# A change to a kernel

A Trainium2 kernel in raw Bass. Each change is traced through the code before it is run; then its result is given, and at the end why.

## The inputs

From the reference program:

~~~python
D_MODEL = 1024
BATCH = 1
SEQ = 128
DEPTH = 2
DEC_BATCH = 1
DEC_SEQ = 512
PAST_LEN = 128
GRID_W = 64
HEAD_DIM = 64
H_A = 4
H_B = 8
H_C = 8
KV_C = 2
NA_KH = 8
NA_KW = 16
ROPE_THETA = 10000.0
N_EXPERTS = 16
N_GROUPS = 4
EXPERTS_PER_GROUP = N_EXPERTS // N_GROUPS
TOP_K = 2
D_EXPERT = 256
Q_BLOCK = 128
N_BRANCH = 3
BRANCH_W = H_B * HEAD_DIM
LN_EPS = 1e-5
RMS_EPS = 1e-6
IN_SPLITS = (2 * H_A * HEAD_DIM, 2 * H_A * HEAD_DIM, H_A * 2 * HEAD_DIM,
             H_B * HEAD_DIM, H_B * HEAD_DIM, H_B * HEAD_DIM,
             H_C * HEAD_DIM, KV_C * HEAD_DIM, KV_C * HEAD_DIM)
V_PIECES = (2, 5, 8)
kernel_name = 'hybrid_diffusion_parallel_mixer_step'
~~~

The reference program's inputs, by name, type and shape:

~~~text
x_prompt: float32 [1, 128, 1024]
x_sample: float32 [1, 512, 1024]
c: float32 [1, 1024]
cache_a_k: float32 [1, 2, 128, 2, 4, 64]
cache_a_v: float32 [1, 2, 128, 4, 128]
cache_b_k: float32 [1, 2, 128, 8, 64]
cache_b_v: float32 [1, 2, 128, 8, 64]
cache_c_k: float32 [1, 2, 128, 2, 64]
cache_c_v: float32 [1, 2, 128, 2, 64]
c_ctx: float32 [1024]
w_mod: float32 [2, 1024, 6144]
b_mod: float32 [2, 6144]
w_in: float32 [2, 1024, 3840]
w_gate: float32 [2, 1024, 3072]
b_gate: float32 [2, 3072]
lam: float32 [2, 4, 64]
a_subln: float32 [2, 128]
rpb: float32 [2, 8, 15, 31]
c_qnorm: float32 [2, 64]
c_knorm: float32 [2, 64]
w_br: float32 [2, 3, 512, 1024]
w_o: float32 [2, 1024, 1024]
ln_g: float32 [2, 2, 1024]
ln_b: float32 [2, 2, 1024]
w_router: float32 [1024, 16]
router_bias: float32 [16]
moe_w1: float32 [2, 16, 1024, 256]
moe_w3: float32 [2, 16, 1024, 256]
moe_w2: float32 [2, 16, 256, 1024]
~~~

## The kernel

This version passes the check below. Parts that the changes do not touch are left out, as marked.

~~~python
import math
import numpy as np
import concourse.bass as bass
from concourse import mybir
from contextlib import ExitStack
D = 1024
KB = D // 128
DEPTH = 2
LAT = 4
NT = LAT + 1
CTX = LAT
TOK = NT * 128
# ... lines 13 to 16 left out
GRID_W, ROWS, NA_KW = 64, 8, 16
GW = GRID_W // LAT
LN_EPS, RMS_EPS = 1e-5, 1e-6
ALPHA = (2.0 * DEPTH) ** 0.25
SLOTS = 6
STRIPS = 4
ITEMS = 17
SLOT_COUNT = ITEMS + 1
TAIL_FILL = (8, 0, 8)
FILL = (
    ((0, 6, 0),) + 6 * ((0, 4, 3),) + 4 * ((0, 4, 2),) + 6 * ((0, 4, 3),) + ((0, 6, 0),),
    ((4, 6, 0),) + 16 * ((0, 4, 3),) + ((0, 6, 0),),
    ((0, 4, 0),) + 8 * ((0, 3, 4), (0, 3, 3)) + ((0, 4, 0),),
)
# ... lines 31 to 37 stand in the diff
MOD_ORDER = ((2, 6, 0), (0, 0, 8))
MOD_SUMS = ((4, 1), (5, 3))
PROJECT_SLOTS = (0, 1, 2, 3, 4, 5) + 3 * (2, 3) + (0, 1) + 4 * (2, 3)
def wall_order():
    order = [("mod", g, k) for g in range(MOD_GROUPS) for k in range(KB)]
    for c in range(8):
        order += [("in", c, 0)] + [("in", c, 1)] * (c < 7)
    for br in range(3):
        order += [("gate", br, q) for q in range(4)]
        order += [("br", br, mg) for mg in range(2)]
    order += [("o", n, h) for n in range(2) for h in range(2)]
    for e in range(NE):
        order += [("w1", e), ("w3", e), ("w2", e)]
    return order
WALL = wall_order()
MOE0 = WALL.index(("w1", 0))
BLOCKS = TOK // 128
EXTRA = (2 * TOK - 1) // 128
NB = NE + 1
def mods_behind(n):
    return [(g, k) for g in (1, 2) for k in range(sum(MOD_ORDER[g - 1][:n]), sum(MOD_ORDER[g - 1][:n + 1]))]
def stream(layer):
    order = []
    if layer == 0:
        order += [(0, ("mod", 0, k)) for k in range(KB)]
    for br in range(3):
        for n, c in enumerate(CHUNKS[br]):
# ... lines 65 to 75 stand in the diff
STREAM = [stream(layer) for layer in range(DEPTH)]
PRELOADED = 3
FIRST_B = [p.index((layer, ("in", CHUNKS[1][0], 0))) for layer, p in enumerate(STREAM)]
SKIPPED = len(PROJECT_SLOTS) - 2
OFFSET = [(len(STREAM[0]) - SKIPPED) * layer % SLOTS for layer in range(DEPTH)]
def slot_of(layer, i):
    j = i - FIRST_B[layer]
    if j >= len(PROJECT_SLOTS):
        i -= SKIPPED
    elif j >= 0:
# ... lines 86 to 92 stand in the diff
def held_by(layer, i):
    return max([j for j in range(i) if slot_of(layer, j) == slot_of(layer, i)], default=None)
def loads_by(layer, i):
    first = PRELOADED if layer else 0
    return len([j for j in range(first, i + 1) if slot_of(layer, j) == slot_of(layer, i)])
NEAR = 256
NEAR_FROM = (0, 64, 192, 256)
NEAR_COLUMN = (16, 8, 8, 0)
BETWEEN = 6
# ... lines 102 to 113 left out
def lat(i):
    return divmod(i - 1, 4)
# ... lines 116 to 121 left out
def build_kernel(nc, A, OUT):
# ... lines 123 to 132 left out
    with ctx:
        ring = sb("ring", [128, SLOTS, PIECE])
# ... lines 135 to 141 left out
        cs = sb("cs", [128, KB, 32])
# ... lines 143 to 171 left out
        R = sb("R", [128, 27136])
        def area(start, size):
            return R[:, start:start + size]
# ... lines 175 to 177 left out
        P = area(8704, 2560).rearrange("p (s a k) -> p s a k", s=2, a=2)
        oT = area(11264, 2560).rearrange("p (b t) -> p b t", b=4)
        PT = area(13824, 1280).rearrange("p (a k) -> p a k", a=2)
        MB = area(15104, 2560).rearrange("p (s k) -> p s k", s=2)
        WB = area(18176, 768).rearrange("p (s r u) -> p s r u", s=2, r=ROWS)
        SG = area(18944, 5120).rearrange("p (m t) -> p m t", m=KB)
        tok = area(24064, 1024).rearrange("p (s k) -> p s k", s=2)
        tmpA, tmpB = area(25088, 512), area(25600, 512)
        VB = [area(25088, 512), area(25600, 512), area(17664, 512)]
# ... lines 187 to 192 stand in the diff
        gain_sin = area(11776, 512).rearrange("p (w t d) -> p w t d", w=2, t=LAT)
        cexp = area(18176, KB * 32).rearrange("p (k n) -> p k n", k=KB)
        lnst = area(26112, 16 * NT).rearrange("p (t a) -> p t a", t=NT)
        x = area(18944, 5120).rearrange("p (t n) -> p t n", t=NT)
        rows = area(0, 8192).rearrange("p (a n) -> p a n", a=8)
        G1 = area(8192, 2048).rearrange("p (v n) -> p v n", v=2)
        yg = area(10240, 512)
        h2 = area(13824, 2048).rearrange("p (s n) -> p s n", s=2)
        SH = area(15872, 2048).rearrange("p (v n) -> p v n", v=2)
# ... lines 202 to 229 left out
        ps = ctx.enter_context(nc.psum_tensor("ps", [128, 8, 512], f32))
# ... lines 231 to 242 left out
        full = [sem(f"piece_loaded_{s}") for s in range(SLOTS)]
        freed, v_freed = sem("pieces_used_by_pe"), sem("pieces_used_by_dve")
# ... lines 245 to 251 left out
        x_out, new_k_out, new_v_out = sem("x_stored"), sem("new_k_stored"), sem("new_v_stored")
        pe_mod, pe_ext = sem("mod_rows_summed"), sem("mod_columns_turned")
# ... lines 254 to 266 left out
        v_chain = sem("dve_chain")
        a_mod, a_hT, a_copy, a_qk = sem("mod_rows_kept"), sem("hT_ready"), sem("unit_copied"), sem("qk_kept")
# ... lines 269 to 282 left out
        v_sq, v_z, v_G, v_ln = sem("squares_summed"), sem("z_ready"), sem("gate_rows_kept"), sem("x_normed")
# ... lines 284 to 296 left out
        class Chain:
            def __init__(self, eng):
                self.eng, self.n = eng, {}
            def step(self, ins, s, wait=True):
                ins.then_inc(s, 1)
                self.n[s.num] = self.n.get(s.num, 0) + 1
                if wait:
                    self.eng.wait_ge(s, self.n[s.num])
# ... lines 305 to 307 left out
        def bank_of(i):
            return (i - PU.index((PU[i][0], CHUNKS[PU[i][0]][0], 0)) + 2) % 4
        def out_bank(i):
            return (i + 2) % 4
        QU = [i for i, (br, c, t) in enumerate(PU) if CHUNK_TYPE[c] != "v" and not turned(c)]
        def by_dve(c, t):
            return c in (6, 7) or (c in (0, 1) and t < LAT)
        DU = [i for i, (br, c, t) in enumerate(PU) if by_dve(c, t)]
        AU = [i for i, (br, c, t) in enumerate(PU) if not by_dve(c, t) or c in (6, 7)]
# ... lines 317 to 319 left out
        NEW_K = [i for i, (br, c, t) in enumerate(PU) if t == CTX and CHUNK_TYPE[c] in ("k", "kv") and not turned(c)]
        def item(br, i):
            return ITEMS * br + i
# ... lines 323 to 326 left out
        def moved(br, i):
            return {0: 1, 1: 2 + i, 2: ITEMS + 2}[br]
        PTC = []
        for br in range(3):
            for s in range(1, SLOT_COUNT + 2):
                if s <= ITEMS:
# ... lines 333 to 335 left out
        ptc_at = {k: n for n, k in enumerate(PTC)}
# ... lines 337 to 383 left out
        def mod_strips(k, bank, w, first):
            for j in range(STRIPS):
                ins = first if j < STRIPS - 1 else nc.tensor.matmul
                last = ins(ps[32 * j:32 * j + 32, bank, :], cs[:, k, :], w[:, 512 * j:512 * j + 512], start=k == 0, stop=k == KB - 1)
            return last
        def mod_turn(out):
            for b in range(4):
                last = nc.tensor.matmul(out[:, 8 * b:8 * b + 8], modraw[:, 128 * b:128 * b + 128], sel[:], start=True, stop=True)
            return last
# ... lines 393 to 432 left out
        def context_flags(ch, e):
            for v, op in enumerate((ALU.is_ge, ALU.is_lt)):
# ... lines 435 to 437 left out
        for layer in range(DEPTH):
            pieces, n_pieces = STREAM[layer], len(STREAM[layer])
            last_layer = layer + 1 == DEPTH
            tail_slots = [slot_of(layer, i) for i in range(n_pieces - 3, n_pieces)]
            with nc.Block() as block:
                @block.sync
                def _(sp):
                    if layer == 0:
                        sp.dma_start(cs[:], A["cs"]).then_inc(cs_in, 16)
                        sp.dma_start(sel[:], A["sel"]).then_inc(sel_in, 16)
                    def slot_free(i):
                        j = held_by(layer, i)
                        if j is not None:
                            by_dve, count = taken_by(layer, j)
                            sp.wait_ge(v_freed if by_dve else freed, count)
                    def load(i, lay, at):
                        s = slot_of(layer, i)
                        sp.dma_start(ring[:, s, :], A["wall"][lay, at]).then_inc(full[s], 16)
# ... lines 456 to 458 left out
                    for i in range(PRELOADED if layer else 0, n_pieces - 3):
                        slot_free(i)
                        lay, what = pieces[i]
                        load(i, lay, WALL.index(what))
                    sp.wait_ge(v_ov, 1)
                    first = sp.value_load(ovi[0:1, 0:1], min_val=0, max_val=3 * (NE - 1))
                    for n, i in enumerate(range(n_pieces - 3, n_pieces)):
                        slot_free(i)
                        load(i, layer, first + (MOE0 + n))
                    if last_layer:
                        sp.dma_start(rowsF[:], A["last_rows"]).then_inc(last_rows_in, 16)
                    if not last_layer:
                        for n in range(PRELOADED):
                            slot_free(n_pieces + n)
                            lay, what = STREAM[layer + 1][n]
                            load(n_pieces + n, lay, WALL.index(what))
                    last = n_pieces + (0 if last_layer else PRELOADED)
                    for i in range(last - SLOTS, last):
                        sp.wait_ge(full[slot_of(layer, i)], 16 * loads_by(layer, i))
                @block.gpsimd
                def _(pool):
                    ch = Chain(pool)
                    if layer == 0:
                        ch.step(nc.gpsimd.memset(half[:], -0.5), g_half)
                        pool.wait_ge(pe_mod, 1)
# ... lines 484 to 503 left out
                    for br in range(3):
                        ns, vw = (4, 512) if br < 2 else (2, 128)
                        if br:
                            pool.wait_ge(pe_pv, ITEMS * br)
# ... lines 508 to 522 left out
                        for c in CHUNKS[br]:
# ... lines 524 to 528 left out
                            i = PU.index((br, c, CTX))
                            typ = CHUNK_TYPE[c]
                            if typ == "k" and turned(c):
                                pool.wait_ge(a_copy, AU.index(PU.index((br, c, units(c) - 1))) + 1)
                                pool.dma_start(OUT["bk"][layer].rearrange("p (b t) -> p b t", b=4), KT[:, :, LTOK:TOK]).then_inc(new_k_out, 16)
                                pool.wait_ge(new_k_out, 16 * (br + 1))
                            elif typ in ("k", "kv"):
                                q = QU.index(i)
                                if i in DU:
                                    pool.wait_ge(v_unit, DU.index(i) + 1)
                                else:
                                    pool.wait_ge(a_copy, AU.index(i) + 1)
                                if typ == "k":
                                    pool.dma_start(OUT["ak"][layer], tok[:, q % 2, 0:512]).then_inc(new_k_out, 16)
                                else:
                                    pool.dma_start(OUT["ck"][layer].rearrange("t (h d) -> t h d", h=2),
                                                   tok[:, q % 2, 0:256].rearrange("p (h a d) -> p h a d", h=2, a=2)[:, :, 0, :]).then_inc(new_k_out, 16)
                                pool.wait_ge(new_k_out, 16 * (br + 1))
                            if typ in ("v", "kv"):
                                pool.wait_ge(a_copy, AU.index(i) + 1)
# ... lines 549 to 554 left out
                        if br == 1:
                            for b in range(1, 4):
                                for g in range(LAT):
                                    masked_bias(b, g)
                                if b < 3:
                                    load_bias(b + 1)
                    pool.wait_ge(pe_pv, 3 * ITEMS)
                    pool.dma_start(rows[:], A["rows"][layer]).then_inc(rows_in, 16)
                    pool.wait_ge(mrow_out, 16 * 2 * STRIPS)
                    def spread(dst, q, s):
# ... lines 565 to 570 stand in the diff
                        pool.wait_ge(v_z, 3 * KB)
                        pool.dma_start(par[:], A["par"][layer + 1]).then_inc(next_par_in, 16)
                    for t in range(NT):
                        pool.wait_ge(v_lnv, (NT if layer else 0) + t + 1)
                        ch.step(nc.gpsimd.tensor_tensor(lnst[:, t, 15:16], small[:, 32 + t:33 + t], half[:, 0:1], ALU.pow), g_rs)
                    def gather(e, s):
                        pool.indirect_dma_start(out=xg[:, s, :], out_offset=None, in_=A["h_rows"],
                                                in_offset=bass.IndirectOffsetOnAxis(ap=idx[:, e:e + 1], axis=0)).then_inc(xg_in[s], 16)
                    pool.wait_ge(h_out[0], 16 * ((NT + 1) // 2))
                    pool.wait_ge(h_out[1], 16 * (NT // 2))
# ... lines 581 to 609 left out
                    if not last_layer:
# ... lines 611 to 616 left out
                def _(pe):
                    piece, owed, waited = [0], [0], set()
                    by_pe = [i for i in range(n_pieces) if not summed_by_dve(layer, i)]
                    def take(kind, j=0):
                        i = by_pe[piece[0] + j]
                        assert pieces[i][1][0] == kind, (pieces[i], kind)
                        if i not in waited and i >= (PRELOADED if layer else 0):
                            waited.add(i)
                            pe.wait_ge(full[slot_of(layer, i)], 16 * loads_by(layer, i))
                        return ring[:, slot_of(layer, i), :]
# ... lines 627 to 629 left out
                    def mm(out, w, m, start, stop, frees=True, **kw):
                        ins = nc.tensor.matmul(out, w, m, start=start, stop=stop, **kw)
                        if frees and owed[0]:
                            owed[0] -= 1
                            ins.then_inc(freed, 1)
                        return ins
                    n_mod = [0]
                    def mod_piece(k, bank):
                        if k == 0 and n_mod[0]:
                            pe.wait_ge(a_mod, n_mod[0])
                        w = take("mod")
                        last = mod_strips(k, bank, w, mm)
                        if k == KB - 1:
# ... lines 643 to 655 stand in the diff
                    def transpose_x(t, bank):
                        if layer == 0:
                            pe.wait_ge(xt_in[t], 16)
                            if t >= 2:
                                pe.wait_ge(a_raw, t - 1)
                        else:
                            pe.wait_ge(a_n, t + 1)
                            if t:
                                pe.wait_ge(a_hT, KB // 2 * t)
# ... lines 665 to 670 left out
                    if layer == 0:
# ... lines 672 to 676 left out
                        for k in range(KB):
                            mod_piece(k, 6)
                            if k < 3:
                                transpose_x(k + 2, 4 * (k % 2))
                        pe.wait_ge(a_mod, 1)
                        mod_turn(ps[:, 7, :]).then_inc(pe_ext, 1)
                        pe.wait_ge(a_raw, NT)
                    def transpose_unit(q):
                        br, c, t = PU[QU[q]]
                        if QU[q] in DU:
                            pe.wait_ge(v_unit, DU.index(QU[q]) + 1)
                        else:
                            pe.wait_ge(a_copy, AU.index(QU[q]) + 1)
# ... lines 690 to 695 left out
                    def project(br):
                        for n, c in enumerate(CHUNKS[br]):
                            if layer and br == 0 and n == 0:
                                transpose_x(0, 4)
                            for t in range(units(c)):
                                i = PU.index((br, c, t))
                                if br and (n, t) == (0, 2):
                                    pe.wait_ge(v_z, KB * br)
                                if i >= 4:
                                    if i - 4 in AU:
                                        pe.wait_ge(a_copy, AU.index(i - 4) + 1)
                                    else:
                                        pe.wait_ge(v_unit, DU.index(i - 4) + 1)
                                w = 512 if c < 7 else 256
                                for k in range(KB):
# ... lines 711 to 722 left out
                                    else:
                                        wk = take("in").rearrange("p (k n) -> p k n", k=8)[:, k, :]
                                    if turned(c):
                                        b, part = divmod(t, 2)
                                        last = mm(ps[:, bank_of(i), 0:320], wk[:, 128 * b:128 * b + 128], hT[:, k, 320 * part:320 * part + 320],
                                                  k == 0, k == KB - 1, frees=k < KB - 1)
                                        continue
                                    last = mm(ps[:, bank_of(i), 0:w], hT[:, k, 128 * t:128 * t + 128], wk, k == 0, k == KB - 1, frees=k < KB - 1)
                                last.then_inc(pe_acc, 1)
# ... lines 732 to 738 stand in the diff
                            fill(br, TAIL_FILL[br])
                            transpose_unit(q)
                    filled, n_first = [0], [0]
                    def fill(br, n):
                        for _ in range(n):
                            h, k = divmod(filled[0] - 16 * KB * br, KB)
                            m, part = divmod(h, 2)
                            if k == 0:
                                if h < 2:
                                    if n_mod[0]:
                                        pe.wait_ge(a_mod, n_mod[0])
                                else:
                                    pe.wait_ge(a_sg, 16 * br + h - 1)
                            w = take("gate").rearrange("p (k n) -> p k n", k=8)
                            ins = mm(ps[:, 6 + part, 0:320], w[:, k, 128 * (m % 2):128 * (m % 2) + 128], hT[:, k, 320 * part:320 * part + 320],
                                     k == 0, k == KB - 1, frees=k < KB - 1)
                            if k == KB - 1:
                                ins.then_inc(pe_gate, 1)
# ... lines 757 to 819 left out
                    def mix_values(br, i):
# ... lines 821 to 835 left out
                        else:
# ... lines 837 to 840 left out
                            for j, kt in enumerate(kts):
# ... lines 842 to 860 left out
                    def attend(br):
                        for s in range(SLOT_COUNT):
                            before, between, after = FILL[br][s]
                            fill(br, before)
                            if s < ITEMS:
# ... lines 866 to 880 left out
                        b = 6 * (m % 2)
                        w = take("br").rearrange("p (k n) -> p k n", k=4)
                        for k in ks:
                            wk = w[:, k, 128 * (m % 4):128 * (m % 4) + 128]
                            mm(ps[:, b, :], wk, oT[:, k, 0:512], k == 0, k == 3)
                            last = mm(ps[:, b + 1, 0:128], wk, oT[:, k, 512:640], k == 0, k == 3, frees=False)
                        return last
                    def merge(br):
                        pe.wait_ge(a_sg, 16 * (br + 1))
# ... lines 890 to 896 stand in the diff
                            pe.wait_ge(a_oT, 5)
                        pe.wait_ge(v_oev, unit_no(br, 5))
                        for m in range(2):
                            branch_out(br, m, range(3, 4)).then_inc(pe_br, 1)
                        for m in range(2, KB):
                            pe.wait_ge(v_z, KB * br + m - 1)
                            branch_out(br, m, range(4)).then_inc(pe_br, 1)
                            if m % 4 == 3:
                                used(1)
# ... lines 906 to 909 left out
                    def transpose_new_x(t, n):
                        pe.wait_ge(v_ln, 2 * t + n + 1)
# ... lines 912 to 935 left out
                    for t in range(NT):
                        for n in range(2):
                            i = 2 * t + n
                            if i >= 4:
                                pe.wait_ge(v_ln, i - 3)
# ... lines 941 to 958 left out
                        if 2 <= t < NT - 1:
                            router_strips(t - 2)
                        if t == NT - 2:
                            router(t - 3)
                    router(1)
                    router_strips(NT - 2)
                    transpose_new_x(NT - 1, 0)
                    router(NT - 2)
                    transpose_new_x(NT - 1, 1)
# ... lines 968 to 976 stand in the diff
                                         start=d == 1, stop=False, skip_group_check=True)
                    nc.tensor.matmul(ps[:, 4, 0:NT * NE], lt[:], selbf[:].rearrange("p t e -> p (t e)"), start=False, stop=True, skip_group_check=True)
                    for t in range(NT):
                        last = nc.tensor.matmul(ps[:, 4, 256:256 + NE], ones[:], selbf[:, t, :], start=t == 0, stop=t == NT - 1)
                    last.then_inc(pe_rank, 1)
                    def fill_slots(e):
                        pe.wait_ge(v_hot, e + 1)
                        if e:
                            pe.wait_ge(v_idx, e)
# ... lines 986 to 1002 left out
                        return last
                    def expert_out(e, w):
                        pe.wait_ge(v_he, e + 1)
                        if e:
                            pe.wait_ge(v_y, e)
                        w = w.rearrange("p (m n) -> p m n", m=2)
                        for n in range(2):
                            for m in range(2):
                                last = mm(ps[:, 4 + n, :], he[:, e % 2, m, :], w[:, m, 512 * n:512 * n + 512], m == 0, m == 1, frees=False)
# ... lines 1012 to 1023 stand in the diff
                        if e >= 2:
                            pe.wait_ge(v_he, e - 1)
                        hidden(e, 0, take("w1", int(e > 0)))
                        if e + 1 < NB:
                            transpose_tokens(e + 1)
                        if e:
                            expert_out(e - 1, take("w2"))
                            used(2)
                            hidden(e, 1, take("w3")).then_inc(pe_h, 1)
# ... lines 1033 to 1042 left out
                def _(act):
# ... lines 1044 to 1047 left out
                    n_mod = [0]
                    def keep_mod(bank):
                        act.wait_ge(pe_mod, n_mod[0] + 1)
                        if layer == 0 and n_mod[0]:
                            act.wait_ge(pe_ext, 1)
                        if n_stored[0]:
                            act.wait_ge(mrow_out, 16 * STRIPS * n_stored[0])
                        ch.step(nc.scalar.copy(modraw[:], ps[:, bank, :]), a_mod)
                        n_mod[0] += 1
                    n_stored = [0]
                    def store_mod(g):
                        for j in range(STRIPS):
                            q, half_row = divmod(STRIPS * (g - 1) + j, 2)
# ... lines 1061 to 1075 left out
                    if layer == 0:
# ... lines 1077 to 1081 left out
                        ch.step(nc.scalar.activation(cexp, cs[:], ACT.Exp, scale=-1.0), a_cs)
# ... lines 1083 to 1085 left out
                        keep_mod(6)
# ... lines 1087 to 1093 left out
                    def tok_free(q):
                        if q >= 2:
                            act.wait_ge(pe_tp, q - 1)
                            n = len([i for i in NEW_K if i in QU and QU.index(i) <= q - 2])
                            if n:
                                act.wait_ge(new_k_out, 16 * n)
# ... lines 1100 to 1108 left out
                    def project(br):
                        if br == 2:
                            act.wait_ge(new_k_out, 32)
                        for c in CHUNKS[br]:
                            for t in range(units(c)):
                                i = PU.index((br, c, t))
# ... lines 1115 to 1117 left out
                                if i in AU:
                                    act.wait_ge(pe_acc, i + 1)
                                    if br == 2:
                                        q = QU.index(i)
                                        if (t, c) not in ((0, 6), (1, 6)):
                                            act.wait_ge(v_unit, DU.index(PU.index((2, *divmod(NT * c + t - 2, NT)))) + 1)
                                        n = 512 if c == 6 else 128
                                        ch.step(nc.scalar.activation(squares[:, q % 2, 0:n], ps[:, bank_of(i), 0:n], ACT.Square), a_raw_c)
                                        ins = nc.scalar.copy(raw[:, q % 2, 0:n], ps[:, bank_of(i), 0:n])
                                        if c == 6:
                                            ch.step(ins, a_copy)
                                        else:
                                            ch.step(ins, a_raw_c)
                                    if br == 2 and c == 6:
                                        pass
                                    elif turned(c):
                                        b, part = divmod(t, 2)
# ... lines 1135 to 1139 left out
                                    else:
                                        q = QU.index(i)
# ... lines 1142 to 1147 left out
                                if follows(br, i):
                                    keep_unit(QU.index(i - 1))
                                if (c, t) in MOD_SUMS:
                                    keep_mod(6)
                                    store_mod(1 + MOD_SUMS.index((c, t)))
# ... lines 1153 to 1162 left out
                    def gates(br, hs):
                        for h in hs:
                            m, part = divmod(h, 2)
# ... lines 1166 to 1174 left out
                    def exps(br, i):
# ... lines 1176 to 1183 left out
                        for a in range(2):
                            dst = P[:, i % 2, a, 0:w]
                            src = dst if br == 1 else pair_score[:, a, :]
                            ins = nc.scalar.activation(dst, src, ACT.Exp, bias=nmax[:, n + a:n + a + 1], accum_out=rsum[:, n + a:n + a + 1])
                        ch.step(ins, a_exp)
# ... lines 1189 to 1204 left out
                    def attend(br):
                        for s in range(SLOT_COUNT):
# ... lines 1207 to 1210 left out
                            if s < ITEMS:
# ... lines 1212 to 1225 left out
                        if layer == 0 and br == 0:
                            for lo in range(NE + 1, NE + EXTRA, 4):
                                n = min(4, NE + EXTRA - lo)
                                act.dma_start(A["y_rows"][lo:lo + n], A["x"][0:n]).then_inc(y_init, 16)
                    def keep_strips(t):
                        act.wait_ge(pe_strip, t + 1)
                        if t >= 2:
                            act.wait_ge(pe_rt, t - 1)
                        ch.step(nc.scalar.copy(strips[:, t % 2, :], ps[:, 5, 0:128]), a_strip)
# ... lines 1235 to 1240 stand in the diff
                    for t in range(NT - 1):
                        store_h2(t)
                        act.wait_ge(pe_hT, 2 * t + 2)
                        ch.step(nc.scalar.copy(hT[:, :, 128 * t:128 * t + 128], flat(6, 1024).rearrange("p (k t) -> p k t", k=KB)), a_h2T)
                        if t:
                            keep_strips(t - 1)
                    keep_strips(NT - 2)
                    for n in range(2):
                        act.wait_ge(pe_hT, 2 * NT - 1 + n)
                        ch.step(nc.scalar.copy(hT[:, 4 * n:4 * n + 4, 128 * CTX:128 * CTX + 128], ps[:, 6 + n, :].rearrange("p (k t) -> p k t", k=4)), a_h2T)
                    keep_strips(NT - 1)
# ... lines 1252 to 1259 stand in the diff
                            act.wait_ge(pe_h, e - 1)
                        ch.step(nc.scalar.copy(xgT[:, e % 2].rearrange("p k t -> p (k t)"), flat(2, 1024)), a_xg)
                    def store_output(e):
                        act.wait_ge(v_y, e + 1)
                        act.dma_start(A["y_rows"][e], ysb[:, e % 2, :]).then_inc(y_out[e % 2], 16)
                    keep_tokens(0)
                    act.wait_ge(v_w, 1)
                    act.dma_start(A["comb"].rearrange("(t p) e -> p t e", p=128), route[:, 7]).then_inc(w_out, 16)
                    gates_ready = 2 + 10 + 2 + (2 if layer else 0)
# ... lines 1269 to 1280 left out
                def _(dve):
# ... lines 1282 to 1302 left out
                    def scale_router(v):
# ... lines 1304 to 1315 left out
                        for a, (w, col) in enumerate(((wr_gain[:, :, :, 0:NE], scale), (wr_shift, shift))):
                            ch.step(V_.tensor_tensor(w[:, v], wr[:], col[:, v, :].unsqueeze(2).to_broadcast([128, KB, NE]), ALU.mult), v_wr)
                            ch.step(V_.reduce_sum(wr_part[:, a, v, :].unsqueeze(2), w[:, v].rearrange("p k e -> p e k"), axis=AX.X), v_wr)
                    if layer == 0:
                        dve.wait_ge(a_cs, 1)
                        ch.step(V_.memset(unit_col, 0.0), v_chain)
                        for v in range(2):
                            ch.step(V_.memset(unit_col[:, v, v:v + 1], 1.0), v_chain)
                        ch.step(V_.tensor_scalar(cexp, cexp, 1.0, None, ALU.add), v_cs)
                        ch.step(V_.reciprocal(cexp, cexp), v_cs)
                        ch.step(V_.tensor_tensor(cs[:], cs[:], cexp, ALU.mult), v_cs)
                        dve.wait_ge(par_in, 16)
                        dve.wait_ge(pe_ext, 1)
# ... lines 1329 to 1359 left out
                    def gain_tables():
                        for n, w in enumerate((qnw, knw)):
# ... lines 1362 to 1376 left out
                    def unit(i):
                        br, c, t = PU[i]
                        q = QU.index(i)
                        if br < 2:
                            dve.wait_ge(pe_acc, i + 1)
                        if q >= 2:
                            dve.wait_ge(pe_tp, q - 1)
                            n = len([j for j in NEW_K if QU.index(j) <= q - 2])
                            if n:
                                dve.wait_ge(new_k_out, 16 * n)
# ... lines 1387 to 1391 left out
                        dve.wait_ge(a_copy, AU.index(i) + 1)
# ... lines 1393 to 1408 left out
                            ch.step(V_.tensor_copy(both[:, :, 1, :], dst), v_unit)
                    def project(br):
                        if br == 1:
                            modulation_partials()
                        if br == 2:
                            gain_tables()
                        for c in CHUNKS[br]:
                            for t in range(NT):
                                i = PU.index((br, c, t))
# ... lines 1418 to 1424 stand in the diff
                            dve.wait_ge(full[slot_of(layer, i)], 16 * loads_by(layer, i))
                            w = ring[:, slot_of(layer, i), :]
                            for v in range(2):
                                c = cs[:, k, v:v + 1]
                                if k == 0:
                                    ins = V_.tensor_scalar(mod_acc[:, v], w, c, None, ALU.mult)
                                else:
                                    ins = V_.scalar_tensor_tensor(mod_acc[:, v], w, c, mod_acc[:, v], ALU.mult, ALU.add)
                                if v == 0:
# ... lines 1434 to 1439 stand in the diff
                            s4 = bank_score.rearrange("p a (b k) -> p a b k", b=4)
                            p4 = P[:, 0, :, 0:512].rearrange("p a (b k) -> p a b k", b=4)
                            m2 = cmax[:].rearrange("p (a b) -> p a b", a=2)
                            for a in range(2):
                                ch.step(V_.tensor_reduce(m2[:, a, :].unsqueeze(2), s4[:, a], axis=AX.X, op=ALU.max), v_chain)
                            for a in range(2):
                                ins = V_.tensor_tensor(p4[:, a], s4[:, a], m2[:, a, :].unsqueeze(2).to_broadcast([128, 4, 128]), ALU.subtract)
                                if a == 0:
                                    ch.step(ins, v_chain)
                                else:
                                    ch.step(ins, v_bias)
# ... lines 1451 to 1463 left out
                    def finish(br, i):
                        dve.wait_ge(a_exp, exps_done(br, i))
                        if i == 0:
# ... lines 1467 to 1477 left out
                            else:
                                for a in range(2):
                                    ins = V_.tensor_tensor(p4[:, a], p4[:, a], v2[:, a, :].unsqueeze(2).to_broadcast([128, 4, 128]), ALU.mult)
                                    if a == 0:
                                        ch.step(ins, v_chain)
                                    else:
                                        ch.step(ins, v_prow)
# ... lines 1485 to 1493 left out
                        else:
                            for a in range(2):
                                ins = V_.tensor_scalar(rows2[:, a], rows2[:, a], rinv[:, o + a:o + a + 1], None, ALU.mult)
                                if a == 0:
                                    ch.step(ins, v_chain)
                                else:
                                    ch.step(ins, v_prow)
# ... lines 1501 to 1516 left out
                    def norm_output(u):
                        a = rms_scaled(4, 128)
                        if u == 0:
                            dve.wait_ge(new_k_out, 16)
# ... lines 1521 to 1524 left out
                    def attend(br):
                        for s in range(ITEMS + 2):
                            done = unit_done(s - 2) if s >= 2 else None
                            if s < ITEMS:
                                maxima(br, s)
                            if done is not None:
                                output(br, done)
                            if br == 2 and 2 <= s <= ITEMS:
                                keep_third(s - 1)
                            if s < ITEMS:
# ... lines 1535 to 1540 stand in the diff
                        for m in range(KB):
                            if br == 2 and m in (3, 4):
                                scale_router(m - 3)
                            dve.wait_ge(a_sg, 16 * br + 2 * m + 2)
                            dve.wait_ge(pe_br, KB * br + m + 1)
                            src = flat(6 * (m % 2), 640)
                            g = sg[br][:, m, :]
                            if br == 0:
                                ch.step(V_.scalar_tensor_tensor(g, g, 1.0, src, ALU.add, ALU.mult), v_z)
                            else:
# ... lines 1551 to 1585 left out
                    for t in range(NT):
# ... lines 1587 to 1591 left out
                        for n in range(2):
# ... lines 1593 to 1596 left out
                            if layer:
                                ch.step(V_.tensor_tensor(x[:, t, cols], x[:, t, cols], yg, ALU.add), v_ln)
                            else:
                                ch.step(V_.scalar_tensor_tensor(x[:, t, cols], x[:, t, cols], ALPHA, yg, ALU.mult, ALU.add), v_ln)
# ... lines 1601 to 1731 left out
                    if not last_layer:
                        dve.wait_ge(next_par_in, 16)
                        dve.wait_ge(pe_ext, 1 + (layer == 0))
# ... lines 1735 to 1772 left out
            with nc.If(n_extra > 1):
                with nc.Fori(1, n_extra) as j:
                    with nc.Block() as block:
                        @block.sync
                        def _(sp):
                            first = sp.value_load(ovi[0:1, bass.ds(j, 1)], min_val=0, max_val=3 * (NE - 1))
                            for n, s in enumerate(tail_slots):
                                sp.dma_start(ring[:, s, :], A["wall"][layer, first + (MOE0 + n)]).then_inc(full[s], 16)
                            for s in tail_slots:
                                sp.wait_ge(full[s], 16)
# ... lines 1783 to 1793 left out
                        def _(pe):
# ... lines 1795 to 1804 left out
                            for n, s in enumerate(tail_slots[0:2]):
                                pe.wait_ge(full[s], 16)
                                w = ring[:, s, :].rearrange("p (k n) -> p k n", k=KB)
# ... lines 1808 to 1813 left out
                            pe.wait_ge(full[tail_slots[2]], 16)
                            w = ring[:, tail_slots[2], :].rearrange("p (m n) -> p m n", m=2)
# ... lines 1816 to 1831 left out
                        def _(dve):
# ... lines 1833 to 1839 left out
                            for v, op in enumerate((ALU.is_ge, ALU.is_lt)):
# ... lines 1841 to 1853 left out
        with nc.Block() as block:
# ... lines 1855 to 1861 left out
            def _(pool):
                ch = Chain(pool)
                fetch_and_scale(pool, ch, DEPTH - 1)
# ... lines 1865 to 1910 left out
    return (np.ascontiguousarray(a.transpose(1, 0, 2).astype(np.float32)) for a in (c, s))
# ... lines 1912 to 1914 left out
def window_mask():
    m = np.full((128, LAT, 3 * GW), FAR, np.float32)
    for g in range(LAT):
        for ci in range(GW):
            c = g * GW + ci
            cs = min(max(c - NA_KW // 2, 0), GRID_W - NA_KW)
            for u in range(3 * GW):
                k = GW * (g - 1) + u
                if cs <= k < cs + NA_KW:
                    m[ci::GW, g, u] = 0
    return by_halves(m.reshape(ROWS, GW, -1), 0).reshape(m.shape)
def lay_out(i):
    f = np.float32
    L = DEPTH
# ... lines 1929 to 1931 left out
    cs = np.zeros((128, KB, 32), f)
    cs[:, :, 0] = i["c"][0].reshape(KB, 128).T
    cs[:, :, 1] = i["c_ctx"].reshape(KB, 128).T
    a["cs"] = cs
# ... lines 1936 to 1958 left out
    for l in range(L):
        for n, p in enumerate(WALL):
            if p[0] == "mod":
# ... lines 1962 to 1970 left out
            elif p[0] == "gate":
# ... lines 1972 to 1996 left out
    for l in range(L):
        for n, q in enumerate((2, 3, 4)):
# ... lines 1999 to 2025 left out
    pad = np.full((L, 8, 15, 3 * GW + GW + 15), FAR, f)
# ... lines 2027 to 2033 left out
def kernel(**inputs):
# ... lines 2035 to 2045 left out
    shapes = {"y": (NT, 128, D), "ak": (DEPTH, 128, 512), "av": (DEPTH, 128, 512), "bk": (DEPTH, 128, 512),
              "bv": (DEPTH, 128, 512), "ck": (DEPTH, 128, 128), "cv": (DEPTH, 128, 128)}
# ... lines 2048 to 2053 left out
    return (y[LTOK:][None], ys[None],
            r["out_ak"].reshape(1, DEPTH, 128, 4, 2, HD).transpose(0, 1, 2, 4, 3, 5), r["out_av"].reshape(1, DEPTH, 128, 4, 2 * HD),
            r["out_bk"].reshape(1, DEPTH, 2, HD, 4, 128).transpose(0, 1, 5, 4, 2, 3).reshape(1, DEPTH, 128, 8, HD), r["out_bv"].reshape(1, DEPTH, 128, 8, HD),
            r["out_ck"].reshape(1, DEPTH, 128, 2, HD), r["out_cv"].reshape(1, DEPTH, 128, 2, HD))
~~~

## The check

Each version is built for the chip and then run in the instruction-level simulator with its race detector on. The run must end, and the outputs must be finite and agree with the reference within bounds. A version can fail by a data race, a semaphore race, a deadlock, NaN or inf, wrong values, a read of memory that it has not written, or a refusal by the build. The simulator fills memory that was never written with NaN and refuses most reads of bytes that still belong to an earlier tile. The race detector takes semaphore waits and drains, with what follows from them, as order. Queue order serves between TensorE's matmuls and transposes, except in the row-tile case below; on another engine it does not order a compute instruction's write after an earlier compute instruction's read, whatever the distance. It also counts as data races, when nothing orders them, two engines on one PSUM bank and 32-partition quadrant, reads included; two matmuls from different row tiles of one tiling mode into one bank and quadrant; and two Pool instructions in which different Q7 cores both read or both write the same 16 partitions, the cores being counted from each operand's start partition. A wait on an engine's compute instruction covers its earlier compute instructions. Most reads of SBUF or PSUM bytes last written under another tensor's name are refused, padding included.

## Change 1, to the kernel above

~~~diff
--- before.py
+++ after.py
@@ -31,7 +31,6 @@
 PIECE = 2048
 FAR = -1e30
 TIE = 1e-30
-MODS_FIRST = 6
 MOD_GROUPS = D * 6 // 2048
 CHUNKS = {0: (2, 0, 1), 1: (3, 4, 5), 2: (6, 7)}
 CHUNK_TYPE = ("q", "k", "v", "q", "k", "v", "q", "kv")
@@ -65,11 +64,12 @@
             order += [(layer, ("in", c, 0))] + [(layer, ("in", c, 1))] * (c < 7)
             if br == 1:
                 order += [(layer, ("mod", g, k)) for g, k in mods_behind(n)]
-        order += [(layer, ("gate", br, q)) for q in range(4)]
+        for q in range(4):
+            order += [(layer, ("gate", br, q))]
+            if br == 2 and layer + 1 < DEPTH:
+                order += [(layer + 1, ("mod", 0, k)) for k in (2 * q, 2 * q + 1)]
         order += [(layer, ("br", br, mg)) for mg in range(2)]
     order += [(layer, ("o", n, h)) for n in range(2) for h in range(2)]
-    if layer + 1 < DEPTH:
-        order += [(layer + 1, ("mod", 0, k)) for k in range(KB)]
     for e in range(NE):
         order += [(layer, (w, e)) for w in ("w1", "w3", "w2")]
     return order + [(layer, (w, NE)) for w in ("w1", "w3", "w2")]
@@ -86,7 +86,9 @@
         i += PROJECT_SLOTS[j] - j
     return (OFFSET[layer] + i) % SLOTS
 def summed_by_dve(layer, i):
-    return i < len(STREAM[layer]) and STREAM[layer][i][0] == layer and STREAM[layer][i][1][0] == "mod" and STREAM[layer][i][1][1] > 0
+    if i >= len(STREAM[layer]) or STREAM[layer][i][1][0] != "mod":
+        return False
+    return STREAM[layer][i][0] > layer or STREAM[layer][i][1][1] > 0
 def taken_by(layer, i):
     dve = summed_by_dve(layer, i)
     return dve, len([j for j in range(i + 1) if summed_by_dve(layer, j) == dve])
@@ -187,6 +189,7 @@
         modraw = area(26624, 512)
         unit_col = area(26240, 64).rearrange("p (v m) -> p v m", v=2)
         mod_acc = area(8704, 4096).rearrange("p (v n) -> p v n", v=2)
+        next_acc = [area(15104, 2048), area(24064, 2048)]
         raw = area(8704, 1024).rearrange("p (s n) -> p s n", s=2)
         squares = area(9728, 1024).rearrange("p (s n) -> p s n", s=2)
         gain_cos = area(11264, 512).rearrange("p (w t d) -> p w t d", w=2, t=LAT)
@@ -565,6 +568,8 @@
                         for v in range(2):
                             pool.dma_start(dst[:, v, :], A["mrows"][v, q].partition_broadcast(128)).then_inc(s, 16)
                     spread(G1, 0, g1_in)
+                    if not last_layer:
+                        pool.wait_ge(pe_mod, 4)
                     spread(SH, 1, g_in)
                     spread(SC, 2, g_in)
                     if not last_layer:
@@ -643,13 +648,13 @@
                             last.then_inc(pe_mod, 1)
                             n_mod[0] += 1
                         used(1)
-                    def sum_partials(g):
+                    def sum_partials(g, acc):
                         pe.wait_ge(v_freed, KB * g)
                         if n_mod[0]:
                             pe.wait_ge(a_mod, n_mod[0])
                         for v in range(2):
                             for j in range(STRIPS):
-                                last = nc.tensor.matmul(ps[32 * j:32 * j + 32, 6, :], unit_col[:, v, :], mod_acc[:, v, 512 * j:512 * j + 512],
+                                last = nc.tensor.matmul(ps[32 * j:32 * j + 32, 6, :], unit_col[:, v, :], acc[v][:, 512 * j:512 * j + 512],
                                                         start=v == 0, stop=v == 1)
                         last.then_inc(pe_mod, 1)
                         n_mod[0] += 1
@@ -732,7 +737,7 @@
                                 if follows(br, i):
                                     transpose_unit(QU.index(i - 1))
                                 if (c, t) in MOD_SUMS:
-                                    sum_partials(1 + MOD_SUMS.index((c, t)))
+                                    sum_partials(1 + MOD_SUMS.index((c, t)), [mod_acc[:, v] for v in range(2)])
                             used(2 if c < 7 else 1)
                         done = len([q for q in QU if PU[q][0] <= br])
                         for q in range(done - LAST_QK[br], done):
@@ -890,7 +895,11 @@
                         pe.wait_ge(v_oev, unit_no(br, 4))
                         if br == 0:
                             pe.wait_ge(a_oT, 4)
+                        if br == 2 and not last_layer:
+                            sum_partials(3, next_acc)
                         for m in range(2):
+                            if m == 1 and br == 2 and not last_layer:
+                                pe.wait_ge(a_mod, n_mod[0])
                             branch_out(br, m, range(3))
                         if br == 0:
                             transpose_out(4)
@@ -968,9 +977,7 @@
                     router_strips(NT - 1)
                     router(NT - 1)
                     if not last_layer:
-                        pe.wait_ge(v_ln, 8)
-                        for k in range(MODS_FIRST):
-                            mod_piece(k, 1)
+                        mod_turn(ps[:, 7, 384:512]).then_inc(pe_ext, 1)
                     pe.wait_ge(v_rt, 1)
                     for d in range(1, NT):
                         nc.tensor.matmul(ps[:, 4, NE * d:NT * NE], ones[:], selbf[:, 0:NT - d, :].rearrange("p t e -> p (t e)"),
@@ -1012,12 +1019,6 @@
                         last.then_inc(pe_e, 1)
                     for e in range(3):
                         fill_slots(e)
-                        if e == 0 and not last_layer:
-                            for k in range(MODS_FIRST, KB):
-                                mod_piece(k, 1)
-                    if not last_layer:
-                        pe.wait_ge(a_mod, n_mod[0])
-                        mod_turn(ps[:, 7, 384:512]).then_inc(pe_ext, 1)
                     transpose_tokens(0)
                     for e in range(NB):
                         pe.wait_ge(a_xg, e + 1)
@@ -1235,6 +1236,8 @@
                     def store_h2(t):
                         act.wait_ge(v_h2, t + 1)
                         act.dma_start(A["h_rows"][128 * t:128 * t + 128, :], h2[:, t % 2, :]).then_inc(h_out[t % 2], 16)
+                    if not last_layer:
+                        keep_mod(6)
                     act.wait_ge(v_z, 3 * KB)
                     for t in range(NT):
                         act.dma_start(x[:, t, :], (A["x_state"] if layer else A["x"])[t]).then_inc(xt_in[t], 16)
@@ -1252,8 +1255,6 @@
                     act.wait_ge(v_logit, 4)
                     ch.step(nc.scalar.activation(route[:, 0], logit, ACT.Tanh, scale=0.5), a_rt)
                     store_h2(NT - 1)
-                    if not last_layer:
-                        keep_mod(1)
                     def keep_tokens(e):
                         act.wait_ge(pe_xg, e + 1)
                         if e >= 2:
@@ -1418,7 +1419,7 @@
                                 if i in DU:
                                     unit(i)
                     def modulation_partials():
-                        for n, i in enumerate(i for i in range(n_pieces) if summed_by_dve(layer, i)):
+                        for n, i in enumerate(i for i in range(n_pieces) if summed_by_dve(layer, i) and pieces[i][0] == layer):
                             k = pieces[i][1][2]
                             if n == KB:
                                 dve.wait_ge(pe_mod, 2 if layer == 0 else 1)
@@ -1434,6 +1435,21 @@
                                     ch.step(ins, v_chain)
                                 else:
                                     ch.step(ins, v_freed)
+                    def next_partials(s):
+                        k, v = divmod(s - 1, 2)
+                        i = pieces.index((layer + 1, ("mod", 0, k)))
+                        if s == 1:
+                            dve.wait_ge(new_k_out, 16 * 3)
+                        dve.wait_ge(full[slot_of(layer, i)], 16 * loads_by(layer, i))
+                        w, c = ring[:, slot_of(layer, i), :], cs[:, k, v:v + 1]
+                        if k == 0:
+                            ins = V_.tensor_scalar(next_acc[v], w, c, None, ALU.mult)
+                        else:
+                            ins = V_.scalar_tensor_tensor(next_acc[v], w, c, next_acc[v], ALU.mult, ALU.add)
+                        if v == 0:
+                            ch.step(ins, v_chain)
+                        else:
+                            ch.step(ins, v_freed)
                     def maxima(br, i):
                         dve.wait_ge(pe_score, item(br, i) + 1)
                         if i == 0:
@@ -1535,6 +1551,8 @@
                                 finish(br, s)
                             if done is not None and br == 0:
                                 norm_output(done)
+                            if br == 2 and not last_layer and 1 <= s < ITEMS:
+                                next_partials(s)
                     for br in range(3):
                         project(br)
                         attend(br)
~~~

### Trace

1. The diff, in order.
- `MODS_FIRST` goes.
- `stream`: the eight next-layer `("mod",0,k)` pieces move from after the `o` pieces to two behind each br 2 gate piece.
- `summed_by_dve` also claims next-layer mods.
- `next_acc` is new: columns 15104..17151 and 24064..26111 of `R`.
- Pool gains `wait_ge(pe_mod, 4)` before the `SH` and `SC` spreads.
- `sum_partials` takes `acc`, and merge(2) calls `sum_partials(3, next_acc)` into bank 6. An `a_mod` wait precedes m=1.
- The tail `mod_piece` calls go, with their `v_ln` wait. `mod_turn` into bank 7, columns 384.., moves before `v_rt`.
- ACT's `keep_mod(1)` becomes an earlier `keep_mod(6)`.
- DVE filters `modulation_partials` and gains `next_partials(s)`.

2. Stream and slots. The length is unchanged, so `OFFSET`, `tail_slots` and the preloads keep their form. From gate 0 of br 2, relative slots are g0=0, m0=1, m1=2, g1=3, m2=4, m3=5, g2=0, m4=1, m5=2, g3=3, m6=4, m7=5, b0=0, b1=1, o0=2, o1=3. Does anything stall? m0 and m1 replace the two `br` pieces of branch 1. g1, m2 and m3 replace the three `in` pieces of branch 2, freed by the `mm` calls that follow, one each.

3. Fill pacing. Branch 2 has 128 gate matmuls. `FILL[2]` totals 4+8*(7+6)+4=112; the tail fill must give 16, which is two calls of 8. One piece lasts 32 matmuls. Hence g1 is first needed near s=2, g2 near s=7 and g3 near s=12. DVE frees m0 at s=2, m1 at s=4, m2 at s=6, m3 at s=8, m5 at s=12 and m7 at s=16. g2 needs only g0; m4 and m5 need m0 and m1; g3 needs g1 and follows m5 on SP. m6 and m7 need m2 and m3. b0 needs g2 and b1 needs m4. No request points forward, so the ring has no cycle.

4. Counts. Layer 0's DVE pieces are 16 (g=1,2) plus 8, in stream order. `next_partials` steps `v_freed` only for v=1: s=2 gives 17, s=8 gives 20, s=16 gives 24. `sum_partials(3,...)` waits `v_freed >= 24`. The loop covers s=1..16, exactly k=0..7 and v=0,1. The filter `pieces[i][0] == layer` leaves `modulation_partials` its 16. In layer 1 the stream has no next-layer mods, so that classification is as before.

5. `next_acc[0]`, 15104..17151, lies in `MB` (15104..17663), clear of `PT` (ends 15104) and `VB[2]` (17664). Can `MB` still be read? It serves branch 1 biases. The first write is at s=1 of branch 2, after DVE waits on a branch 2 `pe_score`, which covers earlier PE work; DVE's own steps wait. Pool's bias work for branch 1 precedes its branch 2 `new_k_out` transfer, on which DVE waits.

6. `next_acc[1]`, 24064..26111, covers `tok`, `tmpA`, `tmpB`, `VB[0]` and `VB[1]`. Its first write is at s=2. At s=1 DVE runs `dve.wait_ge(new_k_out, 16 * 3)`, so the ck DMA read of `tok` has landed. PE's turning of `tok` precedes the scores. Pool issued ck after its branch 0 and 1 value work; the exact `new_v_out` waits are left out. `lnst` begins at 26112 and `unit_col` at 26240, so neither is touched. Does `unit_col` live until merge(2)? It is set only when `layer == 0` yet layer 1 also uses it, so it is kept throughout.

7. Reuse after the sums. `SH` (15872..17919) overlaps `next_acc[0]`; Pool waits `pe_mod >= 4`. Layer 0 counts 1 for its own group, 2 and 3 for the partial sums, 4 for the new one. `G1` (8192..10239) and `rows` (0..8191) do not overlap. `h2` (13824..15871) does, and any `tmpA` use in merge as well; those DVE writes follow `pe_br` waits, and branch 2's first `pe_br` comes after `sum_partials` on PE. The Trainium skill says matmuls start and complete in program order, so this holds. `x` ends at 24064.

8. PSUM bank 6 in merge(2). Gate matmuls used 6 and 7; `pe.wait_ge(a_sg, 48)` closes ACT's reads. `branch_out` with m=1 already wrote bank 6 here with no further wait for br 2, so the passing order had it free. Four strips, each first `start=v == 0`, lie in four different quadrants, so the zero regions in the skill's PSUM page do not clash. m=0 uses banks 0 and 1. m=1 waits `a_mod` for 4, after ACT's read of bank 6.

9. Is there a cycle through ACT? PE at m=1 needs `keep_mod(6)`. ACT reaches it after its gates and before `act.wait_ge(v_z, 3 * KB)`. It needs `pe_mod` 4, `pe_ext` 1 and `mrow_out` 128, the last from two stored groups of four. None depends on m=1. Pool's wait needs only PE's sum. DVE's v_z needs `pe_br`, which follows. No loop forms.

10. `modraw` (26624..27135) must survive from merge to `mod_turn`. The printed areas leave it alone, `lnst` ending at 26192; any unprinted area there cannot be judged. Its old stores were awaited by `mrow_out`. The `a_mod` value 4 was already awaited at m=1.

11. `mod_turn` writes bank 7, columns 384..415, after `router(NT - 1)`. ACT's last read of bank 7 is the copy for `transpose_new_x(NT-1, 1)`; the strips of tile 4 consume that `hT`, though their waits are among the lines left out. Strips sit in bank 5. The router's output bank is not printed; every token tile's transposes overwrite bank 7, so lasting logits there are implausible.

12. The DVE side: `dve.wait_ge(pe_ext, 1 + (layer == 0))` still needs 2. Formerly 2 came after `fill_slots(2)`, itself behind `v_hot` 3 and `v_idx` 2, so DVE's wait must stand after those steps. Could DVE now read bank 7 while `fill_slots(2)` writes it? That needs its slots in bank 7 and DVE not yet waiting for that fill. Both lines are left out. The printed lines do not show a conflict; this stays the residual risk.

13. Arithmetic. `unit_col` puts the partition sums of v in row v, as for groups 1 and 2; each `next_acc` is fp32 and k=0 initialises it. `cs` is ready, and both DVE inputs span all partitions. The values match the old sum up to rounding.

14. Weighing: no certain fault emerges. The riskiest new access is `next_acc` over `tok`, `MB` and later `SH`, closed by `new_k_out` 48, `v_freed` 24 and `pe_mod` 4. The earlier `mod_turn` in bank 7 is the remaining possible race. The forecast is a pass.

Verdict before the run: it passes the check (chance of passing: 76 in 100).

### Result

The version passed the check. It also gave the right result on a Trainium2 chip.

## Why change 1 passed

A near version failed with a data race:

~~~text
RaceCondition: Single-core race (core 0)
WRITE(R) without proper synchronization with prior op READ(R) which is PE instruction #2024, but this WRITE is only synchronized with PE instructions through #2022. The current op is SDMA packets on SWDGE queue 0 (qPoolDynamic) engines 0,1,2,3,4,5,6,7,8,9,10,11,12,13,14,15 (#28 on engine 0).
Prior Instruction I-3286 :  PE Matmult out=[dt.float32@ps_set+134144:[[4096, 32], [1, 512]]] in=[dt.float32@R_set+15616:[[27136, 128], [1, 512]], dt.float32@R_set+26240:[[27136, 128], [1, 32]]] start_tensor_calc=True stop_tensor_calc=False tile_size=(128, 32) tile_position=(0, 32) 
[cut]
~~~

From that version to this one:

~~~diff
--- before.py
+++ after.py
@@ -569,4 +569,6 @@
                             pool.dma_start(dst[:, v, :], A["mrows"][v, q].partition_broadcast(128)).then_inc(s, 16)
                     spread(G1, 0, g1_in)
+                    if not last_layer:
+                        pool.wait_ge(pe_mod, 4)
                     spread(SH, 1, g_in)
                     spread(SC, 2, g_in)
~~~

The tightest place is a reuse of `R`. `next_acc[0]` is columns 15104 to 17151 and `SH` is 15872 to 17919, so 1280 columns are shared. In `merge(2)` of layer 0, `sum_partials(3, next_acc)` reads those columns by matmul, while Pool's `spread(SH, 1, g_in)` overwrites them by DMA.

Pool's earlier waits do not reach those matmuls. `pe_pv` at `3 * ITEMS` covers the value work, and `mrow_out` at 128 follows only the stores of groups 1 and 2. The added `pool.wait_ge(pe_mod, 4)` does reach them: layer 0 counts 1 for group 0, then 2 and 3 for the partial sums, and 4 on the last matmul of the new sum. The Trainium skill's TensorE page says matmuls complete in program order, so this increment covers all eight (two values of v, four strips each).

The near version lacks exactly this wait. Its message names a matmul reading `R` from 15616, which is 15104 + 512 (v=0, j=1), with `unit_col` at 26240, against a write on `qPoolDynamic` ordered only through PE #2022. The message cuts off the write's address. `SH` is the likely writer, since it starts inside the 15616 to 16127 read. The rule, from the message and the code, is that a DMA may not overwrite bytes that another engine's compute instructions read before a wait covers their last reader.

The trace in hindsight. Step 7 decided it: it found the overlap of `SH` with `next_acc[0]`, and steps 7 and 14 name `pe_mod` 4 as its guard. Step 3 assumed two tail fills, since `LAST_QK` is not printed. Steps 6, 10, 11 and 12 leaned on left-out lines: the `new_v_out` waits, other users of the `modraw` columns, the router's bank, and the `fill_slots` and DVE reads around bank 7. The simulator pass settles the doubt over the earlier `mod_turn` for the race detector, and the chip run gave right values.

To carry over. When a new accumulator borrows columns that a later DMA refills, check that the DMA's issuing engine waits on the accumulator's last reader; waits on earlier work of that same engine do not cover it.
